# A change to a kernel

A Trainium2 kernel in raw Bass. Each change is traced through the code before it is run; then its result is given, and at the end why.

## The inputs

From the reference program:

~~~python
D_MODEL = 1024
BATCH = 1
SEQ = 1024
DEPTH = 1
N_HEADS = 8
HEAD_DIM = 64
ATTN_WIDTH = N_HEADS * HEAD_DIM
IDX_HEADS = 8
IDX_DIM = 64
INDEX_TOPK_MAX = 256
CONV_WIDTH = 512
CONV_GROUPS = 8
CONV_K = 3
N_BRANCHES = 2
D_FF = 2816
FFN_CONV_K = 3
Q_BLOCK = 64
EPS = 1e-6
kernel_name = "hybrid_gated_dsa_shortconv_convffn"
SPLIT_SIZES = (
    ATTN_WIDTH,
    ATTN_WIDTH,
    ATTN_WIDTH,
    IDX_HEADS * IDX_DIM,
    IDX_DIM,
    IDX_HEADS,
    CONV_WIDTH,
    CONV_WIDTH,
    CONV_WIDTH,
    N_BRANCHES * D_MODEL,
)
IN_COLS = sum(SPLIT_SIZES)
_drawn_inputs = setup_inputs
def setup_inputs(seed: int = 0) -> dict:
    key = jax.random.key(seed)
    ks = jax.random.split(key, 16)
    f32 = jnp.float32
    def nrm(k, shape, scale):
        return jax.random.normal(k, shape, f32) * scale
    return {
        "x": jax.random.normal(ks[0], (BATCH, SEQ, D_MODEL), f32),
        "norm_mix_g": 1.0 + nrm(ks[1], (DEPTH, D_MODEL), 0.02),
        "w_in": nrm(ks[2], (DEPTH, D_MODEL, IN_COLS), D_MODEL ** -0.5),
        "b_gate": nrm(ks[3], (DEPTH, N_BRANCHES * D_MODEL), 0.02),
        "w_attn_out": nrm(ks[4], (DEPTH, ATTN_WIDTH, D_MODEL), ATTN_WIDTH ** -0.5),
        "conv_w": nrm(ks[5], (DEPTH, CONV_K, CONV_WIDTH), CONV_K ** -0.5),
        "w_conv_out": nrm(ks[6], (DEPTH, CONV_WIDTH, D_MODEL), CONV_WIDTH ** -0.5),
        "w_o": nrm(ks[7], (DEPTH, D_MODEL, D_MODEL), D_MODEL ** -0.5),
        "norm_ffn_g": 1.0 + nrm(ks[8], (DEPTH, D_MODEL), 0.02),
        "w_up": nrm(ks[9], (DEPTH, D_MODEL, 2 * D_FF), D_MODEL ** -0.5),
        "ffn_conv_w": nrm(ks[10], (DEPTH, FFN_CONV_K, 2 * D_FF), FFN_CONV_K ** -0.5),
        "w_down": nrm(ks[11], (DEPTH, D_FF, D_MODEL), D_FF ** -0.5),
        "norm_final_g": 1.0 + nrm(ks[12], (D_MODEL,), 0.02),
    }
def setup_inputs(seed=0):
    import zlib
    import numpy as np
    out = dict(_drawn_inputs(seed))
    spreads = {}
    factors = {'b_gate': 8.0, 'norm_ffn_g': 4.434, 'norm_final_g': 2.894}
    for name, (base, spread) in spreads.items():
        noise = np.random.default_rng([zlib.crc32(name.encode()), seed]).standard_normal(out[name].shape)
        drawn = base * np.exp(spread * noise) if base else spread * noise
        out[name] = __import__('jax').numpy.asarray(drawn.astype(out[name].dtype))
    for name, factor in factors.items():
        out[name] = (out[name] * factor).astype(out[name].dtype)
    return out
~~~

## The kernel

This version passes the check below. Parts that the changes do not touch are left out, as marked.

~~~python
from contextlib import ExitStack, contextmanager
import numpy as np
import concourse.bass as bass
from concourse import mybir
P = 128
D = 1024
S = 1024
DT = D // P
ST = S // P
NH = 8
HD = 64
PT_ = NH * HD // P
CW = 512
CT = CW // P
FF = 2816
FT = FF // P
TOPK = 256
EPS = 1e-6
HALF = 512
Q0, K0, V0 = 0, 512, 1024
IQ0, IK0, IW0 = 1536, 2048, 2112
CH0, CB0, CC0, G0 = 2120, 2632, 3144, 3656
PAIRS = ST * PT_
C_IKW = 0
C_IQ = 1
C_CONV = 5
C_GROUP = 17
C_Q = 29
C_K = 33
C_V = 37
C_GA = 41
C_AO = 49
C_WO = 53
C_FF = 61
N_CHUNKS = 127
T_GMIX, T_GFFN, T_GFIN, T_BIAS = 0, 8, 16, 24
T_CONV = 40
T_FCONV = T_CONV + 3 * CT
N_CONST = T_FCONV + 3 * 2 * FT
TAKEN = -3e38
ACAUSAL = -1e38
UNCHOSEN = -2e38
MASKED = -1e30
def mask_at(t):
    return P * t * (t + 1) // 2
def wide(w):
    return w // PT_ >= 4
def s_names(w):
    return [("s", w, 0), ("s", w, 1)] if wide(w) else [("s", w)]
def pt_names(w):
    return [("pt", w, 0), ("pt", w, 1)] if wide(w) else [("pt", w, 0)]
def tickets():
    order = ["n0_sum", "n0_bc", "ikw", *[("iq", p) for p in range(PT_)], "iw_tok"]
    order += [("dots", t, h) for t in range(2, ST) for h in range(NH)]
    order += [("conv", n) for n in range(3 * CT)]
    for j in range(4):
        order += [("gc", 2 * j), ("gc", 2 * j + 1), ("co", 2 * j), ("co", 2 * j + 1)]
    order += [("q", p) for p in range(PT_)] + [("k", p) for p in range(PT_)]
    order += [("v", 0)]
    for p in range(1, PT_):
        order += [("v", p), ("vt", p - 1)]
    order += [("ga", 0), ("vt", PT_ - 1)] + [("ga", e) for e in range(1, DT)]
    order += s_names(0) + s_names(1)
    for w in range(PAIRS + 1):
        if w < PAIRS:
            order += pt_names(w)
        if w + 2 < PAIRS:
            order += s_names(w + 2)
        if w >= 1:
            order += [("o", w - 1)]
    order += [("ao", e) for e in range(DT)] + [("wo", e) for e in range(DT)]
    order += ["n1_sum", "n1_bc"]
    order += [("up", 0, m) for m in range(4)]
    for g in range(1, FT // 2):
        order += [("up", g, m) for m in range(4)] + [("dn", g - 1, e) for e in range(DT)]
    order += [("dn", FT // 2 - 1, e) for e in range(DT)]
    order += ["n2_sum", "n2_bc"]
    return {name: n for n, name in enumerate(order)}
def build(nc, xT, wts, consts, outT, bc_dram, ga_dram):
    f32, f32r = mybir.dt.float32, mybir.dt.float32r
    ALU, ACT = mybir.AluOpType, mybir.ActivationFunctionType
    ds = bass.ds
    U = tickets()
    scale = float(HD) ** -0.5
    iw_scale = float(NH) ** -0.5 * float(HD) ** -0.5
    KB = 1024
    base = 16512
    X = base
    Q = X + 64 * KB
    M = Q + 80 * KB
    W = M + 18 * KB
    G = W + 28 * KB
    Z = G + 8 * KB
    def at(name, shape, dt, where):
        return nc.alloc_sbuf_tensor_at(name, [P, *shape], dt, offset=where)
# ... lines 96 to 100 left out
    ident = at("ident", [P], f32, Z + 1024)
    ones = at("ones", [P], f32, Z + 1536)
    small = at("small", [64], f32, Z + 2048)
    iw_tok = at("iw_tok", [ST, NH], f32, Z + 2304)
    att_small = at("att_small", [4, 4], f32, Z + 2560)
    top8 = at("top8", [8], f32, Z + 2624)
    xn_hi = at("xn_hi", [DT, S], f32r, X)
    xn_lo = at("xn_lo", [DT, S], f32r, X + 32 * KB)
    x_in = at("x_in", [DT, S], f32, Q)
# ... lines 110 to 122 left out
    q_raw = at("q_raw", [PT_, S], f32, Q)
    k_hi = at("k_hi", [PT_, S], f32r, Q + 16 * KB)
    k_lo = at("k_lo", [PT_, S], f32r, Q + 32 * KB)
    v_hi = at("v_hi", [ST, NH * HD], f32r, Q + 48 * KB)
    v_lo = at("v_lo", [ST, NH * HD], f32r, Q + 64 * KB)
    mask = at("mask", [ST * (ST + 1) // 2 * P], f32, M)
    probs = at("probs", [2, 2, S], f32, X)
    qs_hi = at("qs_hi", [2, PT_, P], f32r, X + 16 * KB)
    qs_lo = at("qs_lo", [2, PT_, P], f32r, X + 20 * KB)
    pt_hi = at("pt_hi", [2, ST, 2 * P], f32r, X + 32 * KB)
    pt_lo = at("pt_lo", [2, ST, 2 * P], f32r, X + 48 * KB)
    at_hi = at("at_hi", [PT_, S], f32r, X + 32 * KB)
    at_lo = at("at_lo", [PT_, S], f32r, X + 48 * KB)
    gate_in = at("gate_in", [2, 2, S], f32, M)
# ... lines 137 to 145 left out
    with ctx:
        pair = [ctx.enter_context(nc.psum_tensor(f"pair{i}", [P, S], f32)) for i in range(4)]
        def sem(name):
            return ctx.enter_context(nc.semaphore(name))
# ... lines 150 to 153 left out
        out_ready = sem("out_ready")
# ... lines 155 to 167 left out
        ga_stored = [sem("ga_stored0"), sem("ga_stored1")]
        k_staged, k_lo_done, v_staged, v_lo_done = sem("k_staged"), sem("k_lo_done"), sem("v_staged"), sem("v_lo_done")
        qs_hi_done, qs_lo_done = sem("qs_hi_done"), sem("qs_lo_done")
        exp_done, recip_done, probs_done = sem("exp_done"), sem("recip_done"), sem("probs_done")
        pt_hi_done, at_hi_done, at_lo_done = sem("pt_hi_done"), sem("at_hi_done"), sem("at_lo_done")
        gate_loaded = [sem("gate_loaded0"), sem("gate_loaded1")]
        merged, mg_hi_done, mg_lo_done = sem("merged"), sem("mg_hi_done"), sem("mg_lo_done")
# ... lines 175 to 178 left out
        block = ctx.enter_context(nc.Block())
        def wait_output(eng, name, more=0):
            eng.wait_ge(out_ready, U[name] + 1 + more)
        def wait_evacuated(eng, name, laps=0):
            eng.wait_ge(evacuated[U[name] % 4], U[name] // 4 + 1 + laps)
        def psum(name):
            return pair[U[name] % 4]
        def freed(name):
            return evacuated[U[name] % 4]
        def logits_of(w, a):
            n = (w // PT_ + 1) * P
            return (("s", w, a), slice(0, n)) if wide(w) else (("s", w), slice(a * HALF, a * HALF + n))
        last_of = [("ikw")] + [("iq", p) for p in range(PT_)] + [("conv", n) for n in range(12)]
        for j in range(4):
            last_of += [("gc", 2 * j), ("gc", 2 * j + 1), ("co", 2 * j + 1)]
        last_of += [("q", p) for p in range(4)] + [("k", p) for p in range(4)] + [("v", p) for p in range(4)]
# ... lines 195 to 201 left out
        def _(sp):
            def load_chunk(c, lap=None):
                if c >= 3:
                    sp.wait_ge(w_lo_done, c - 2 + (0 if lap is None else 12 * lap))
                src = wts[c] if lap is None else wts[ds(c + 12 * lap, 1)].rearrange("a p n -> p (a n)")
                sp.dma_start(w_raw[:, c % 3].rearrange("p a b -> p (a b)"), src).then_inc(w_loaded[c % 3], 16)
# ... lines 208 to 210 left out
            for c in range(C_AO + 5):
# ... lines 212 to 218 left out
                if 0 <= e < DT:
                    wait_evacuated(sp, ("ga", e))
                    sp.dma_start(ga_dram[e], stage[:, e % 2]).then_inc(ga_stored[e % 2], 16)
            wait_evacuated(sp, s_names(PAIRS - 1)[-1])
            for n in range(2):
                sp.wait_ge(bc_stored[n], 16 * DT // 2)
                sp.wait_ge(ga_stored[n], 16 * DT // 2)
            for e in range(DT):
                if e >= 2:
                    sp.wait_ge(merged, e - 1)
                sp.dma_start(gate_in[:, e % 2, 0], ga_dram[e]).then_inc(gate_loaded[e % 2], 16)
                sp.dma_start(gate_in[:, e % 2, 1], bc_dram[e]).then_inc(gate_loaded[e % 2], 16)
                if e == 1:
                    wait_evacuated(sp, ("o", PAIRS - 1))
                    for d in range(DT):
                        sp.dma_start(h[:, d], xT[d]).then_inc(x_loaded[d], 16)
            for c in range(C_AO + 5, C_FF + 6):
                load_chunk(c)
# ... lines 237 to 239 left out
            for d in range(DT):
                sp.wait_ge(out_scaled, d + 1)
                sp.dma_start(outT[d], nrm_x[:, d % 2]).then_inc(out_stored[d % 2], 16)
            for n in range(2):
                sp.wait_ge(out_stored[n], 16 * DT // 2)
        @block.tensor
        def _(pe):
            def take_pair(name, more=0, laps=0):
                if U[name] >= 4:
                    pe.wait_ge(evacuated[U[name] % 4], U[name] // 4 + laps)
            def three(out, w_h, w_l, x_h, x_l, first, last):
                nc.tensor.matmul(out, w_h, x_h, start=first, stop=False)
                nc.tensor.matmul(out, w_h, x_l, start=False, stop=False)
                return nc.tensor.matmul(out, w_l, x_h, start=False, stop=last)
            def product(name, slot, blocks, x_h, x_l, each_k=None):
                for half in range(2):
                    cols = slice(half * HALF, (half + 1) * HALF)
                    for n, b in enumerate(blocks):
                        if each_k is not None and half == 0:
                            each_k(n)
                        last = three(psum(name)[:, cols], w_hi[:, slot, b], w_lo[:, slot, b],
                                     x_h(n)[:, cols], x_l(n)[:, cols], n == 0, n == len(blocks) - 1)
                last.then_inc(out_ready, 1)
            def chunk(c, names, x_h, x_l, each_k=None, lap=None, laps_psum=0):
                pe.wait_ge(w_lo_done, c + 1 + (0 if lap is None else 12 * lap))
                per = 8 // len(names)
                for n, name in enumerate(names):
                    take_pair(name, laps=laps_psum)
                    product(name, c % 2, range(n * per, (n + 1) * per), x_h, x_l, each_k)
# ... lines 269 to 285 left out
            def from_xn():
                return (lambda k: xn_hi[:, k]), (lambda k: xn_lo[:, k])
# ... lines 288 to 323 left out
            def v_transposes(p):
                take_pair(("vt", p))
                wait_evacuated(pe, ("v", p))
                for t in range(ST):
                    last = nc.tensor.transpose(psum(("vt", p))[:, t * P:(t + 1) * P],
                                               stage[:, 0, t * P:(t + 1) * P], ident[:])
                last.then_inc(out_ready, 1)
            for p in range(PT_):
                chunk(C_V + p, [("v", p)], *from_xn())
# ... lines 333 to 335 left out
            v_transposes(PT_ - 1)
            for e in range(1, DT):
                chunk(C_GA + e, [("ga", e)], *from_xn())
            def logits(w):
                t, p = divmod(w, PT_)
                pe.wait_ge(qs_lo_done, t + 1)
                for name in s_names(w):
                    take_pair(name)
                for a in range(2):
                    r = slice(HD * a, HD * a + HD)
                    name, c = logits_of(w, a)
                    for k0 in range(0, (t + 1) * P, HALF):
                        k1 = min(k0 + HALF, (t + 1) * P)
                        last = three(psum(name)[:, c.start + k0:c.start + k1],
                                     qs_hi[r, t % 2, p], qs_lo[r, t % 2, p],
                                     k_hi[r, p, k0:k1], k_lo[r, p, k0:k1], True, True)
                    if wide(w) or a == 1:
                        last.then_inc(out_ready, 1)
            def transpose_probs(w):
                for b, name in enumerate(pt_names(w)):
                    take_pair(name)
                    for a in range(2):
                        pe.wait_ge(probs_done, 2 * w + a + 1)
                        for kb in range(4 * b, min(4 * b + 4, w // PT_ + 1)):
                            col = (2 * (kb - 4 * b) + a) * P
                            last = nc.tensor.transpose(psum(name)[:, col:col + P],
                                                       probs[:, w % 2, a, kb * P:(kb + 1) * P], ident[:])
                    last.then_inc(out_ready, 1)
            def probs_times_v(w):
                t, p = divmod(w, PT_)
                take_pair(("o", w))
                for name in pt_names(w):
                    wait_evacuated(pe, name)
                for kb in range(t + 1):
                    last = three(psum(("o", w))[:, 0:2 * P], v_hi[:, kb, p * P:(p + 1) * P],
                                 v_lo[:, kb, p * P:(p + 1) * P], pt_hi[:, w % 2, kb], pt_lo[:, w % 2, kb],
                                 kb == 0, kb == t)
                last.then_inc(out_ready, 1)
            pe.wait_ge(k_lo_done, PT_)
            pe.wait_ge(v_lo_done, PT_)
            logits(0)
            logits(1)
            for w in range(PAIRS + 1):
                if w < PAIRS:
                    transpose_probs(w)
                if w + 2 < PAIRS:
                    logits(w + 2)
                if w >= 1:
                    probs_times_v(w - 1)
            for j in range(4):
                chunk(C_AO + j, [("ao", 2 * j), ("ao", 2 * j + 1)], lambda k: at_hi[:, k], lambda k: at_lo[:, k],
                      each_k=(lambda k: pe.wait_ge(at_lo_done, k + 1)) if j == 0 else None)
            for e in range(DT):
                chunk(C_WO + e, [("wo", e)], lambda k: mg_hi[:, k], lambda k: mg_lo[:, k],
                      each_k=(lambda k: pe.wait_ge(mg_lo_done, k + 1)) if e == 0 else None)
            norm(1)
            def up(g, c, more=None, laps=0):
                for m in range(4):
                    chunk(c + m, [("up", g, m)], lambda k: xm_hi[:, k], lambda k: xm_lo[:, k],
                          each_k=(lambda k: pe.wait_ge(norm_lo, DT + k + 1)) if g == 0 and m == 0 else None,
                          lap=more, laps_psum=laps)
            def down(g, c, more=None, laps=0):
                pe.wait_ge(u_lo_done, 2 * g + 2 + (0 if more is None else 4 * more))
                for n in range(2):
                    chunk(c + n, [("dn", g, 4 * n + e) for e in range(4)],
                          lambda k: u_hi[:, g % 2, k], lambda k: u_lo[:, g % 2, k], lap=more, laps_psum=laps)
# ... lines 402 to 409 left out
        def _(act):
            A = nc.scalar
            def split(c, lap=None):
                act.wait_ge(w_loaded[c % 3], 16 * (c // 3 + 1) + (0 if lap is None else 64 * lap))
                if c >= 2:
                    wait_output(act, last_of[c - 2], 0 if lap is None else 24 * lap)
                A.copy(w_hi[:, c % 2], w_raw[:, c % 3]).then_inc(w_hi_done, 1)
            def norm(n, src, arrived):
                for d in range(DT):
                    arrived(d)
                    if DT * n + d >= 2:
                        act.wait_ge(acc_done, DT * n + d - 1)
                    A.activation(stage[:, d % 2], src[:, d], ACT.Square).then_inc(square_done, 1)
                act.wait_ge(var_done, n + 1)
                A.activation(small[:, 8:16], small[:, 0:8], ACT.Sqrt).then_inc(sqrt_done, 1)
            def norm_split(n, hi):
                for d in range(DT):
                    act.wait_ge(scaled_done, DT * n + d + 1)
                    A.copy(hi[:, d], nrm_x[:, d % 2]).then_inc(norm_hi, 1)
            def after(c):
                split(c + 2)
# ... lines 431 to 455 left out
            def conv_hi(p):
                act.wait_ge(conv_step, 5 * (p + 1))
                A.copy(cv_hi[:, p], conv_b[:, p]).then_inc(conv_hi_done, 1)
# ... lines 459 to 502 left out
            def v_split(p):
                wait_output(act, ("vt", p))
                src = psum(("vt", p))[:].rearrange("p (t c) -> p t c", c=P)
                if p:
                    act.wait_ge(v_lo_done, p)
                A.copy(stage[:, 1], psum(("vt", p))[:]).then_inc(v_staged, 1)
                A.copy(v_hi[:, :, p * P:(p + 1) * P], src).then_inc(freed(("vt", p)), 1)
# ... lines 510 to 519 left out
            for e in range(DT):
# ... lines 521 to 528 left out
                A.activation(stage[:, e % 2], psum(("ga", e))[:], ACT.Sigmoid,
                             bias=const[:, T_BIAS + e:T_BIAS + e + 1]).then_inc(freed(("ga", e)), 1)
                after(C_GA + e)
            def q_split(t):
                if t == 0:
                    wait_output(act, ("ga", DT - 1))
                else:
                    wait_output(act, s_names(PT_ * (t - 1))[-1])
                A.copy(qs_hi[:, t % 2], q_raw[:, :, t * P:(t + 1) * P]).then_inc(qs_hi_done, 1)
            def exponentials(w, a):
                n = (w // PT_ + 1) * P
                x = probs[:, w % 2, a, 0:n]
                wait_evacuated(act, logits_of(w, a)[0])
                k = 2 * (w % 2) + a
                A.activation(x, x, ACT.Exp, scale=-1.0, bias=att_small[:, 0, k:k + 1],
                             accum_out=att_small[:, 1, k:k + 1]).then_inc(exp_done, 1)
            def probs_hi(w, b):
                n = 2 * P * (min(4 * b + 4, w // PT_ + 1) - 4 * b)
                name = ("pt", w, b)
                wait_output(act, name)
                if w >= 2:
                    wait_output(act, ("o", w - 2))
                A.copy(pt_hi[:, w % 2, 4 * b:4 * b + n // (2 * P)], psum(name)[:, 0:n]).then_inc(pt_hi_done, 1)
            def outputs(w):
                t, p = divmod(w, PT_)
                name = ("o", w)
                wait_output(act, name)
                cols = slice(t * P, (t + 1) * P)
                A.copy(q_raw[0:HD, p, cols], psum(name)[0:HD, 0:P])
                A.copy(q_raw[HD:P, p, cols], psum(name)[HD:P, P:2 * P]).then_inc(freed(name), 1)
            q_split(0)
            exponentials(0, 0)
            exponentials(0, 1)
            for w in range(PAIRS + 2):
                if w >= 2:
                    outputs(w - 2)
                if w < PAIRS:
                    probs_hi(w, 0)
                if w + 1 < PAIRS:
                    exponentials(w + 1, 0)
                if w < PAIRS and wide(w):
                    probs_hi(w, 1)
                if w + 1 < PAIRS:
                    exponentials(w + 1, 1)
                if w % PT_ == 1 and w // PT_ + 1 < ST:
                    q_split(w // PT_ + 1)
            wait_evacuated(act, ("o", PAIRS - 1))
            for p in range(PT_):
                A.copy(at_hi[:, p], q_raw[:, p]).then_inc(at_hi_done, 1)
            for e in range(DT):
                act.wait_ge(merged, e + 1)
                A.copy(mg_hi[:, e], stage[:, e % 2]).then_inc(mg_hi_done, 1)
                if e % 2:
                    after(C_AO + e // 2)
            def h_ready(e):
                wait_evacuated(act, ("wo", e))
                if e == 0:
                    act.wait_ge(mg_lo_done, DT)
# ... lines 587 to 596 left out
            def tap2(g, m, col, more=0, laps=0, wait_slot=True):
                wait_output(act, ("up", g, m), more)
                A.activation(ff_t[:, m], psum(("up", g, m))[:], ACT.Copy, scale=const[:, col]).then_inc(tap2_done, 1)
# ... lines 600 to 619 left out
            def ffn_hi(g, a, groups, j):
                act.wait_ge(ff_done, 2 * groups + a + 1)
                A.copy(u_hi[:, g % 2, a], ff_t[:, 2 * a + 1]).then_inc(u_hi_done, 1)
# ... lines 623 to 640 left out
        def _(pool):
            G_ = nc.gpsimd
            def lo(c, lap=None):
                pool.wait_ge(w_hi_done, c + 1 + (0 if lap is None else 12 * lap))
                G_.tensor_tensor(w_lo[:, c % 2], w_raw[:, c % 3], w_hi[:, c % 2].bitcast(f32),
                                 ALU.subtract).then_inc(w_lo_done, 1)
# ... lines 647 to 690 left out
            def v_lo_part(p):
                pool.wait_ge(v_staged, p + 1)
                wait_evacuated(pool, ("vt", p))
                G_.tensor_tensor(v_lo[:, :, p * P:(p + 1) * P],
                                 stage[:, 1].rearrange("p (t c) -> p t c", c=P),
                                 v_hi[:, :, p * P:(p + 1) * P].bitcast(f32), ALU.subtract).then_inc(v_lo_done, 1)
            for p in range(PT_):
                lo(C_V + p + 2)
# ... lines 699 to 701 left out
            v_lo_part(PT_ - 1)
            for c in range(C_GA + 3, C_AO + 2):
                lo(c)
            for v in range(2 * PAIRS):
                w, a = divmod(v, 2)
                x = probs[:, w % 2, a, 0:(w // PT_ + 1) * P]
                k = 2 * (w % 2) + a
                pool.wait_ge(recip_done, v + 1)
                G_.tensor_scalar(x, x, att_small[:, 2, k:k + 1], None, ALU.mult).then_inc(probs_done, 1)
            for c in range(C_AO + 2, C_FF + 6):
                lo(c)
            def u_lo_part(g, a, n):
                pool.wait_ge(u_hi_done, n)
                G_.tensor_tensor(u_lo[:, g % 2, a], ff_t[:, 2 * a + 1], u_hi[:, g % 2, a].bitcast(f32),
                                 ALU.subtract).then_inc(u_lo_done, 1)
            u_lo_part(0, 0, 1)
            u_lo_part(0, 1, 2)
# ... lines 719 to 728 left out
        def _(dve):
            V = nc.vector
            steps = {}
            def step(s, ins):
                steps[s.name] = steps.get(s.name, 0) + 1
                ins.then_inc(s, 1)
                dve.wait_ge(s, steps[s.name])
            def accumulate(n, d):
                dve.wait_ge(square_done, DT * n + d + 1)
                if DT * n + d:
                    dve.wait_ge(acc_done, DT * n + d)
                if d == 0:
                    if n:
                        wait_output(dve, f"n{n - 1}_sum")
                    V.tensor_copy(nrm_acc[:], stage[:, 0]).then_inc(acc_done, 1)
                else:
                    V.tensor_tensor(nrm_acc[:], nrm_acc[:], stage[:, d % 2], ALU.add).then_inc(acc_done, 1)
# ... lines 746 to 770 left out
                def low(d):
                    dve.wait_ge(norm_hi, DT * n + d + 1)
                    V.tensor_tensor(lo_[:, d], nrm_x[:, d % 2], hi[:, d].bitcast(f32),
                                    ALU.subtract).then_inc(norm_lo, 1)
# ... lines 775 to 829 left out
            def choose(t):
                score = mask[:, mask_at(t):mask_at(t + 1)]
                V.tensor_scalar(score, score, UNCHOSEN, MASKED, ALU.is_gt, ALU.mult).then_inc(mask_done, 1)
            def convolve(p):
                for n in range(3):
                    wait_evacuated(dve, ("conv", 3 * p + n))
                def tap(k):
                    return const[:, T_CONV + k * CT + p:T_CONV + k * CT + p + 1]
                u, y, b = conv_c[:, p], conv_h[:, p], conv_b[:, p]
                step(conv_step, V.tensor_tensor(u, u, y, ALU.mult))
                step(conv_step, V.tensor_scalar(y, u, tap(2), None, ALU.mult))
                step(conv_step, V.scalar_tensor_tensor(y[:, 1:S], u[:, 0:S - 1], tap(1), y[:, 1:S], ALU.mult, ALU.add))
                step(conv_step, V.scalar_tensor_tensor(y[:, 2:S], u[:, 0:S - 2], tap(0), y[:, 2:S], ALU.mult, ALU.add))
                step(conv_step, V.tensor_tensor(b, b, y, ALU.mult))
            ROUNDS = TOPK // 8
# ... lines 845 to 855 left out
            for t in range(5, ST):
                topk_rounds(t, ROUNDS)
                choose(t)
            dve.wait_ge(mask_done, ST - 2)
            def q_split(t):
                dve.wait_ge(qs_hi_done, t + 1)
                V.tensor_tensor(qs_lo[:, t % 2], q_raw[:, :, t * P:(t + 1) * P], qs_hi[:, t % 2].bitcast(f32),
                                ALU.subtract).then_inc(qs_lo_done, 1)
            def masked_max(w, a):
                t = w // PT_
                n = (t + 1) * P
                name, cols = logits_of(w, a)
                wait_output(dve, name)
                if w >= 2:
                    wait_output(dve, pt_names(w - 2)[-1])
                k = 2 * (w % 2) + a
                ins = V.tensor_tensor_reduce(out=probs[:, w % 2, a, 0:n], in0=psum(name)[:, cols],
                                             in1=mask[:, mask_at(t):mask_at(t + 1)], scale=-scale, scalar=3e38,
                                             op0=ALU.add, op1=ALU.min, accum_out=att_small[:, 0, k:k + 1])
                if wide(w) or a == 1:
                    ins.then_inc(freed(name), 1)
            def reciprocal(w, a):
                k = 2 * (w % 2) + a
                dve.wait_ge(exp_done, 2 * w + a + 1)
                V.reciprocal(att_small[:, 2, k:k + 1], att_small[:, 1, k:k + 1]).then_inc(recip_done, 1)
            pt_seen = [0]
            def probs_lo(w, b):
                n = 2 * P * (min(4 * b + 4, w // PT_ + 1) - 4 * b)
                blocks = slice(4 * b, 4 * b + n // (2 * P))
                name = ("pt", w, b)
                pt_seen[0] += 1
                dve.wait_ge(pt_hi_done, pt_seen[0])
                V.tensor_tensor(pt_lo[:, w % 2, blocks], psum(name)[:, 0:n], pt_hi[:, w % 2, blocks].bitcast(f32),
                                ALU.subtract).then_inc(freed(name), 1)
            q_split(0)
            for a in range(2):
                masked_max(0, a)
            for a in range(2):
                reciprocal(0, a)
            for w in range(PAIRS):
                more = w + 1 < PAIRS
                if more:
                    masked_max(w + 1, 0)
                    if not wide(w + 1):
                        masked_max(w + 1, 1)
                probs_lo(w, 0)
                if more:
                    if wide(w + 1):
                        masked_max(w + 1, 1)
                    reciprocal(w + 1, 0)
                if wide(w):
                    probs_lo(w, 1)
                if more:
                    reciprocal(w + 1, 1)
                if w % PT_ == 1 and w // PT_ + 1 < ST:
                    q_split(w // PT_ + 1)
            for p in range(PT_):
                dve.wait_ge(at_hi_done, p + 1)
                V.tensor_tensor(at_lo[:, p], q_raw[:, p], at_hi[:, p].bitcast(f32), ALU.subtract).then_inc(at_lo_done, 1)
            def merge_lo(e):
                dve.wait_ge(mg_hi_done, e + 1)
                V.tensor_tensor(mg_lo[:, e], stage[:, e % 2], mg_hi[:, e].bitcast(f32),
                                ALU.subtract).then_inc(mg_lo_done, 1)
            for e in range(DT):
                wait_output(dve, ("ao", e))
# ... lines 921 to 930 left out
            def add_to_h(name, e, more=0):
                wait_output(dve, name, more)
                V.tensor_tensor(h[:, e], psum(name)[:], h[:, e], ALU.add).then_inc(freed(name), 1)
# ... lines 934 to 941 left out
            def conv_taps(g, m, groups, i=None):
                j = 0 if i is None else i
                base_col = T_FCONV + 12 * g + 3 * m
                def tap(k):
                    return const[:, base_col + k:base_col + k + 1] if i is None else const[:, ds(base_col + k + 24 * i, 1)]
                t, src = ff_t[:, m], psum(("up", g, m))
                dve.wait_ge(tap2_done, 4 * groups + m + 1)
                V.scalar_tensor_tensor(t[:, 1:S], src[:, 0:S - 1], tap(1), t[:, 1:S], ALU.mult,
                                       ALU.add).then_inc(tap1_done, 1)
                dve.wait_ge(tap1_done, 4 * groups + m + 1)
                V.scalar_tensor_tensor(t[:, 2:S], src[:, 0:S - 2], tap(0), t[:, 2:S], ALU.mult,
                                       ALU.add).then_inc(freed(("up", g, m)), 1)
            def gate_times_value(g, a, groups, i=None):
                j = 0 if i is None else i
                dve.wait_ge(silu_done, 2 * groups + a + 1)
                wait_evacuated(dve, ("up", g, 2 * a + 1), 6 * j)
                V.tensor_tensor(ff_t[:, 2 * a + 1], ff_t[:, 2 * a + 1], stage[:, a], ALU.mult).then_inc(ff_done, 1)
            def ffn_group(g, i=None):
                groups = g if i is None else g + 2 * i
                conv_taps(g, 0, groups, i)
                conv_taps(g, 1, groups, i)
                gate_times_value(g, 0, groups, i)
                conv_taps(g, 2, groups, i)
                conv_taps(g, 3, groups, i)
                gate_times_value(g, 1, groups, i)
# ... lines 967 to 987 left out
    def cols(w, c0):
        return w[:, c0:c0 + P].reshape(-1, P, P).transpose(1, 0, 2)
# ... lines 990 to 996 left out
    def two(w, j):
        return np.concatenate([cols(w, (2 * j) * P), cols(w, (2 * j + 1) * P)], axis=1)
# ... lines 999 to 1005 left out
    def up(g):
        return [cols(w_up, c) for a in range(2) for c in ((2 * g + a) * P, FF + (2 * g + a) * P)]
    def down(g):
        rows = w_down[2 * g * P:(2 * g + 2) * P]
        return [np.concatenate([cols(rows, (4 * n + e) * P) for e in range(4)], axis=1) for n in range(2)]
# ... lines 1011 to 1015 left out
def kernel(**inputs):
# ... lines 1017 to 1022 left out
    def per_channel(v):
        return v.reshape(-1, P).T
# ... lines 1025 to 1032 left out
    ins = [nc.dram_tensor(n, v.shape, f32, kind="ExternalInput").ap() for n, v in arrays.items()]
    out = nc.dram_tensor("outT_dram", (DT, P, S), f32, kind="ExternalOutput").ap()
    bc_dram = nc.dram_tensor("bc_dram", (DT, P, S), f32, kind="Internal").ap()
    ga_dram = nc.dram_tensor("ga_dram", (DT, P, S), f32, kind="Internal").ap()
# ... lines 1037 to 1041 left out
~~~

## The check

Each version is built for the chip and then run in the instruction-level simulator with its race detector on. The run must end, and the outputs must be finite and agree with the reference within bounds. A version can fail by a data race, a semaphore race, a deadlock, NaN or inf, wrong values, a read of memory that it has not written, or a refusal by the build. The simulator fills memory that was never written with NaN and refuses most reads of bytes that still belong to an earlier tile.

## Change 1, to the kernel above

~~~diff
--- before.py
+++ after.py
@@ -48,7 +48,7 @@
 def s_names(w):
     return [("s", w, 0), ("s", w, 1)] if wide(w) else [("s", w)]
 def pt_names(w):
-    return [("pt", w, 0), ("pt", w, 1)] if wide(w) else [("pt", w, 0)]
+    return [("pt", w, 0), ("pt", w, 1)] if wide(w) else [("pt", w)]
 def tickets():
     order = ["n0_sum", "n0_bc", "ikw", *[("iq", p) for p in range(PT_)], "iw_tok"]
     order += [("dots", t, h) for t in range(2, ST) for h in range(NH)]
@@ -62,12 +62,13 @@
     order += [("ga", 0), ("vt", PT_ - 1)] + [("ga", e) for e in range(1, DT)]
     order += s_names(0) + s_names(1)
     for w in range(PAIRS + 1):
-        if w < PAIRS:
-            order += pt_names(w)
-        if w + 2 < PAIRS:
-            order += s_names(w + 2)
+        t, p = divmod(w, PT_)
+        a, b = (pt_names(w) if w < PAIRS else []), (s_names(w + 2) if w + 2 < PAIRS else [])
+        order += a[:1] + b[:1] + a[1:] + b[1:]
         if w >= 1:
             order += [("o", w - 1)]
+        if p == PT_ - 1:
+            order += [("sums", t)]
     order += [("ao", e) for e in range(DT)] + [("wo", e) for e in range(DT)]
     order += ["n1_sum", "n1_bc"]
     order += [("up", 0, m) for m in range(4)]
@@ -102,8 +103,10 @@
     ones = at("ones", [P], f32, Z + 1536)
     small = at("small", [64], f32, Z + 2048)
     iw_tok = at("iw_tok", [ST, NH], f32, Z + 2304)
-    att_small = at("att_small", [4, 4], f32, Z + 2560)
-    top8 = at("top8", [8], f32, Z + 2624)
+    negmax = at("negmax", [4], f32, Z + 2560)
+    sums = at("sums", [2, NH], f32, Z + 2592)
+    top8 = at("top8", [8], f32, Z + 2656)
+    recips = at("recips", [2, NH], f32, Z + 2688)
     xn_hi = at("xn_hi", [DT, S], f32r, X)
     xn_lo = at("xn_lo", [DT, S], f32r, X + 32 * KB)
     x_in = at("x_in", [DT, S], f32, Q)
@@ -129,8 +132,10 @@
     probs = at("probs", [2, 2, S], f32, X)
     qs_hi = at("qs_hi", [2, PT_, P], f32r, X + 16 * KB)
     qs_lo = at("qs_lo", [2, PT_, P], f32r, X + 20 * KB)
-    pt_hi = at("pt_hi", [2, ST, 2 * P], f32r, X + 32 * KB)
-    pt_lo = at("pt_lo", [2, ST, 2 * P], f32r, X + 48 * KB)
+    rc_wide = at("rc_wide", [2, PT_, P], f32, X + 24 * KB)
+    rc_tok = at("rc_tok", [2, PT_, P], f32, X + 28 * KB)
+    pt_hi = at("pt_hi", [2, ST, 2, P], f32r, X + 32 * KB)
+    pt_lo = at("pt_lo", [2, ST, 2, P], f32r, X + 48 * KB)
     at_hi = at("at_hi", [PT_, S], f32r, X + 32 * KB)
     at_lo = at("at_lo", [PT_, S], f32r, X + 48 * KB)
     gate_in = at("gate_in", [2, 2, S], f32, M)
@@ -168,7 +173,8 @@
         ga_stored = [sem("ga_stored0"), sem("ga_stored1")]
         k_staged, k_lo_done, v_staged, v_lo_done = sem("k_staged"), sem("k_lo_done"), sem("v_staged"), sem("v_lo_done")
         qs_hi_done, qs_lo_done = sem("qs_hi_done"), sem("qs_lo_done")
-        exp_done, recip_done, probs_done = sem("exp_done"), sem("recip_done"), sem("probs_done")
+        exp_done, recip_done = sem("exp_done"), sem("recip_done")
+        rc_widened, at_scaled = sem("rc_widened"), sem("at_scaled")
         pt_hi_done, at_hi_done, at_lo_done = sem("pt_hi_done"), sem("at_hi_done"), sem("at_lo_done")
         gate_loaded = [sem("gate_loaded0"), sem("gate_loaded1")]
         merged, mg_hi_done, mg_lo_done = sem("merged"), sem("mg_hi_done"), sem("mg_lo_done")
@@ -188,6 +194,9 @@
         def logits_of(w, a):
             n = (w // PT_ + 1) * P
             return (("s", w, a), slice(0, n)) if wide(w) else (("s", w), slice(a * HALF, a * HALF + n))
+        def transposed(w, a):
+            n = (w // PT_ + 1) * P
+            return (("pt", w, a), slice(0, n)) if wide(w) else (("pt", w), slice(a * HALF, a * HALF + n))
         last_of = [("ikw")] + [("iq", p) for p in range(PT_)] + [("conv", n) for n in range(12)]
         for j in range(4):
             last_of += [("gc", 2 * j), ("gc", 2 * j + 1), ("co", 2 * j + 1)]
@@ -336,30 +345,30 @@
             v_transposes(PT_ - 1)
             for e in range(1, DT):
                 chunk(C_GA + e, [("ga", e)], *from_xn())
-            def logits(w):
+            def logits(w, a):
                 t, p = divmod(w, PT_)
-                pe.wait_ge(qs_lo_done, t + 1)
-                for name in s_names(w):
+                r = slice(HD * a, HD * a + HD)
+                name, c = logits_of(w, a)
+                if a == 0:
+                    pe.wait_ge(qs_lo_done, t + 1)
+                if wide(w) or a == 0:
                     take_pair(name)
-                for a in range(2):
-                    r = slice(HD * a, HD * a + HD)
-                    name, c = logits_of(w, a)
-                    for k0 in range(0, (t + 1) * P, HALF):
-                        k1 = min(k0 + HALF, (t + 1) * P)
-                        last = three(psum(name)[:, c.start + k0:c.start + k1],
-                                     qs_hi[r, t % 2, p], qs_lo[r, t % 2, p],
-                                     k_hi[r, p, k0:k1], k_lo[r, p, k0:k1], True, True)
-                    if wide(w) or a == 1:
-                        last.then_inc(out_ready, 1)
-            def transpose_probs(w):
-                for b, name in enumerate(pt_names(w)):
+                for k0 in range(0, (t + 1) * P, HALF):
+                    k1 = min(k0 + HALF, (t + 1) * P)
+                    last = three(psum(name)[:, c.start + k0:c.start + k1],
+                                 qs_hi[r, t % 2, p], qs_lo[r, t % 2, p],
+                                 k_hi[r, p, k0:k1], k_lo[r, p, k0:k1], True, True)
+                if wide(w) or a == 1:
+                    last.then_inc(out_ready, 1)
+            def transpose_probs(w, a):
+                name, c = transposed(w, a)
+                if wide(w) or a == 0:
                     take_pair(name)
-                    for a in range(2):
-                        pe.wait_ge(probs_done, 2 * w + a + 1)
-                        for kb in range(4 * b, min(4 * b + 4, w // PT_ + 1)):
-                            col = (2 * (kb - 4 * b) + a) * P
-                            last = nc.tensor.transpose(psum(name)[:, col:col + P],
-                                                       probs[:, w % 2, a, kb * P:(kb + 1) * P], ident[:])
+                pe.wait_ge(exp_done, 2 * w + a + 1)
+                for kb in range(w // PT_ + 1):
+                    last = nc.tensor.transpose(psum(name)[:, c.start + kb * P:c.start + (kb + 1) * P],
+                                               probs[:, w % 2, a, kb * P:(kb + 1) * P], ident[:])
+                if wide(w) or a == 1:
                     last.then_inc(out_ready, 1)
             def probs_times_v(w):
                 t, p = divmod(w, PT_)
@@ -368,20 +377,37 @@
                     wait_evacuated(pe, name)
                 for kb in range(t + 1):
                     last = three(psum(("o", w))[:, 0:2 * P], v_hi[:, kb, p * P:(p + 1) * P],
-                                 v_lo[:, kb, p * P:(p + 1) * P], pt_hi[:, w % 2, kb], pt_lo[:, w % 2, kb],
-                                 kb == 0, kb == t)
+                                 v_lo[:, kb, p * P:(p + 1) * P],
+                                 pt_hi[:, w % 2, kb].rearrange("p a q -> p (a q)"),
+                                 pt_lo[:, w % 2, kb].rearrange("p a q -> p (a q)"), kb == 0, kb == t)
+                last.then_inc(out_ready, 1)
+            def reciprocals(t):
+                name = ("sums", t)
+                take_pair(name)
+                pe.wait_ge(rc_widened, t + 1)
+                for p in range(PT_):
+                    last = nc.tensor.transpose(psum(name)[:, p * P:(p + 1) * P], rc_wide[:, t % 2, p], ident[:])
                 last.then_inc(out_ready, 1)
             pe.wait_ge(k_lo_done, PT_)
             pe.wait_ge(v_lo_done, PT_)
-            logits(0)
-            logits(1)
+            for w in range(2):
+                for a in range(2):
+                    logits(w, a)
             for w in range(PAIRS + 1):
-                if w < PAIRS:
-                    transpose_probs(w)
-                if w + 2 < PAIRS:
-                    logits(w + 2)
+                if w < PAIRS and wide(w):
+                    for a in range(2):
+                        transpose_probs(w, a)
+                        if w + 2 < PAIRS:
+                            logits(w + 2, a)
+                elif w < PAIRS:
+                    for a in range(2):
+                        transpose_probs(w, a)
+                    for a in range(2):
+                        logits(w + 2, a)
                 if w >= 1:
                     probs_times_v(w - 1)
+                if w % PT_ == PT_ - 1:
+                    reciprocals(w // PT_)
             for j in range(4):
                 chunk(C_AO + j, [("ao", 2 * j), ("ao", 2 * j + 1)], lambda k: at_hi[:, k], lambda k: at_lo[:, k],
                       each_k=(lambda k: pe.wait_ge(at_lo_done, k + 1)) if j == 0 else None)
@@ -536,19 +562,21 @@
                     wait_output(act, s_names(PT_ * (t - 1))[-1])
                 A.copy(qs_hi[:, t % 2], q_raw[:, :, t * P:(t + 1) * P]).then_inc(qs_hi_done, 1)
             def exponentials(w, a):
-                n = (w // PT_ + 1) * P
-                x = probs[:, w % 2, a, 0:n]
+                t, p = divmod(w, PT_)
+                x = probs[:, w % 2, a, 0:(t + 1) * P]
                 wait_evacuated(act, logits_of(w, a)[0])
-                k = 2 * (w % 2) + a
-                A.activation(x, x, ACT.Exp, scale=-1.0, bias=att_small[:, 0, k:k + 1],
-                             accum_out=att_small[:, 1, k:k + 1]).then_inc(exp_done, 1)
-            def probs_hi(w, b):
-                n = 2 * P * (min(4 * b + 4, w // PT_ + 1) - 4 * b)
-                name = ("pt", w, b)
+                if t >= 2 and p == 0 and a == 0:
+                    act.wait_ge(recip_done, t - 1)
+                k, c = 2 * (w % 2) + a, 2 * p + a
+                A.activation(x, x, ACT.Exp, scale=-1.0, bias=negmax[:, k:k + 1],
+                             accum_out=sums[:, t % 2, c:c + 1]).then_inc(exp_done, 1)
+            def probs_hi(w, a):
+                name, c = transposed(w, a)
                 wait_output(act, name)
-                if w >= 2:
+                if w >= 2 and a == 0:
                     wait_output(act, ("o", w - 2))
-                A.copy(pt_hi[:, w % 2, 4 * b:4 * b + n // (2 * P)], psum(name)[:, 0:n]).then_inc(pt_hi_done, 1)
+                A.copy(pt_hi[:, w % 2, 0:w // PT_ + 1, a],
+                       psum(name)[:, c].rearrange("p (k q) -> p k q", q=P)).then_inc(pt_hi_done, 1)
             def outputs(w):
                 t, p = divmod(w, PT_)
                 name = ("o", w)
@@ -556,23 +584,30 @@
                 cols = slice(t * P, (t + 1) * P)
                 A.copy(q_raw[0:HD, p, cols], psum(name)[0:HD, 0:P])
                 A.copy(q_raw[HD:P, p, cols], psum(name)[HD:P, P:2 * P]).then_inc(freed(name), 1)
+            def reciprocals(t):
+                wait_output(act, ("sums", t))
+                if t >= 2:
+                    act.wait_ge(at_scaled, t - 1)
+                A.copy(rc_tok[:, t % 2].rearrange("p a b -> p (a b)"),
+                       psum(("sums", t))[:, 0:PT_ * P]).then_inc(freed(("sums", t)), 1)
             q_split(0)
-            exponentials(0, 0)
-            exponentials(0, 1)
+            for w in range(2):
+                for a in range(2):
+                    exponentials(w, a)
             for w in range(PAIRS + 2):
                 if w >= 2:
                     outputs(w - 2)
+                    if (w - 2) % PT_ == PT_ - 1:
+                        reciprocals((w - 2) // PT_)
                 if w < PAIRS:
-                    probs_hi(w, 0)
-                if w + 1 < PAIRS:
-                    exponentials(w + 1, 0)
-                if w < PAIRS and wide(w):
-                    probs_hi(w, 1)
-                if w + 1 < PAIRS:
-                    exponentials(w + 1, 1)
-                if w % PT_ == 1 and w // PT_ + 1 < ST:
+                    for a in range(2):
+                        probs_hi(w, a)
+                if w + 2 < PAIRS:
+                    for a in range(2):
+                        exponentials(w + 2, a)
+                if w % PT_ == 0 and w // PT_ + 1 < ST:
                     q_split(w // PT_ + 1)
-            wait_evacuated(act, ("o", PAIRS - 1))
+            act.wait_ge(at_scaled, ST)
             for p in range(PT_):
                 A.copy(at_hi[:, p], q_raw[:, p]).then_inc(at_hi_done, 1)
             for e in range(DT):
@@ -702,12 +737,23 @@
             v_lo_part(PT_ - 1)
             for c in range(C_GA + 3, C_AO + 2):
                 lo(c)
-            for v in range(2 * PAIRS):
-                w, a = divmod(v, 2)
-                x = probs[:, w % 2, a, 0:(w // PT_ + 1) * P]
-                k = 2 * (w % 2) + a
-                pool.wait_ge(recip_done, v + 1)
-                G_.tensor_scalar(x, x, att_small[:, 2, k:k + 1], None, ALU.mult).then_inc(probs_done, 1)
+            def widen(t):
+                pool.wait_ge(recip_done, t + 1)
+                if t >= 2:
+                    wait_output(pool, ("sums", t - 2))
+                G_.tensor_copy(rc_wide[:, t % 2].rearrange("p a (b c) -> p (a b) c", c=HD),
+                               recips[:, t % 2].unsqueeze(2).to_broadcast([P, NH, HD])).then_inc(rc_widened, 1)
+            def scale_outputs(t):
+                wait_evacuated(pool, ("sums", t))
+                for p in range(PT_):
+                    wait_evacuated(pool, ("o", PT_ * t + p))
+                x = q_raw[:, :, t * P:(t + 1) * P]
+                G_.tensor_tensor(x, x, rc_tok[:, t % 2], ALU.mult).then_inc(at_scaled, 1)
+            for t in range(ST):
+                widen(t)
+                if t:
+                    scale_outputs(t - 1)
+            scale_outputs(ST - 1)
             for c in range(C_AO + 2, C_FF + 6):
                 lo(c)
             def u_lo_part(g, a, n):
@@ -867,48 +913,39 @@
                 name, cols = logits_of(w, a)
                 wait_output(dve, name)
                 if w >= 2:
-                    wait_output(dve, pt_names(w - 2)[-1])
+                    wait_output(dve, transposed(w - 2, a)[0])
                 k = 2 * (w % 2) + a
                 ins = V.tensor_tensor_reduce(out=probs[:, w % 2, a, 0:n], in0=psum(name)[:, cols],
                                              in1=mask[:, mask_at(t):mask_at(t + 1)], scale=-scale, scalar=3e38,
-                                             op0=ALU.add, op1=ALU.min, accum_out=att_small[:, 0, k:k + 1])
+                                             op0=ALU.add, op1=ALU.min, accum_out=negmax[:, k:k + 1])
                 if wide(w) or a == 1:
                     ins.then_inc(freed(name), 1)
-            def reciprocal(w, a):
-                k = 2 * (w % 2) + a
-                dve.wait_ge(exp_done, 2 * w + a + 1)
-                V.reciprocal(att_small[:, 2, k:k + 1], att_small[:, 1, k:k + 1]).then_inc(recip_done, 1)
-            pt_seen = [0]
-            def probs_lo(w, b):
-                n = 2 * P * (min(4 * b + 4, w // PT_ + 1) - 4 * b)
-                blocks = slice(4 * b, 4 * b + n // (2 * P))
-                name = ("pt", w, b)
-                pt_seen[0] += 1
-                dve.wait_ge(pt_hi_done, pt_seen[0])
-                V.tensor_tensor(pt_lo[:, w % 2, blocks], psum(name)[:, 0:n], pt_hi[:, w % 2, blocks].bitcast(f32),
-                                ALU.subtract).then_inc(freed(name), 1)
+            def probs_lo(w, a):
+                name, c = transposed(w, a)
+                blocks = slice(0, w // PT_ + 1)
+                dve.wait_ge(pt_hi_done, 2 * w + a + 1)
+                ins = V.tensor_tensor(pt_lo[:, w % 2, blocks, a],
+                                      psum(name)[:, c].rearrange("p (k q) -> p k q", q=P),
+                                      pt_hi[:, w % 2, blocks, a].bitcast(f32), ALU.subtract)
+                if wide(w) or a == 1:
+                    ins.then_inc(freed(name), 1)
             q_split(0)
-            for a in range(2):
-                masked_max(0, a)
-            for a in range(2):
-                reciprocal(0, a)
+            for w in range(2):
+                for a in range(2):
+                    masked_max(w, a)
             for w in range(PAIRS):
-                more = w + 1 < PAIRS
-                if more:
-                    masked_max(w + 1, 0)
-                    if not wide(w + 1):
-                        masked_max(w + 1, 1)
-                probs_lo(w, 0)
-                if more:
-                    if wide(w + 1):
-                        masked_max(w + 1, 1)
-                    reciprocal(w + 1, 0)
-                if wide(w):
-                    probs_lo(w, 1)
-                if more:
-                    reciprocal(w + 1, 1)
-                if w % PT_ == 1 and w // PT_ + 1 < ST:
-                    q_split(w // PT_ + 1)
+                t, p = divmod(w, PT_)
+                if p == PT_ - 1:
+                    dve.wait_ge(exp_done, NH * (t + 1))
+                    if t >= 2:
+                        dve.wait_ge(rc_widened, t - 1)
+                    V.reciprocal(recips[:, t % 2], sums[:, t % 2]).then_inc(recip_done, 1)
+                for a in range(2):
+                    probs_lo(w, a)
+                    if w + 2 < PAIRS:
+                        masked_max(w + 2, a)
+                if p == 0 and t + 1 < ST:
+                    q_split(t + 1)
             for p in range(PT_):
                 dve.wait_ge(at_hi_done, p + 1)
                 V.tensor_tensor(at_lo[:, p], q_raw[:, p], at_hi[:, p].bitcast(f32), ALU.subtract).then_inc(at_lo_done, 1)
~~~

### Trace

1. Hunks in order.
 - `pt_names`: a narrow w has one name, `("pt", w)`.
 - `tickets`: interleaves pt and s names and adds `("sums", t)` after each w with p = 3.
 - SBUF: `negmax`, `sums`, `top8`, `recips` at Z+2560 and up; `rc_wide`, `rc_tok` at X+24 KB and X+28 KB; `pt_hi`/`pt_lo` become [2, ST, 2, P].
 - Semaphores: `probs_done` goes, `rc_widened` and `at_scaled` come. `transposed` is new.
 - PE: `logits` and `transpose_probs` work per (w, a); `reciprocals(t)` is added.
 - ACT: exponentials run two pairs ahead, sums are kept per t, `reciprocals(t)` copies PSUM to `rc_tok`, and `q_split` moves.
 - Pool: `widen` and `scale_outputs` replace the multiply on `probs`.
 - DVE: one reciprocal per t, `probs_lo` per a, and masked maxima two pairs ahead.

2. Space. `negmax` takes 2560 to 2576, `sums` 2592 to 2656, `top8` 2656 to 2688, `recips` 2688 to 2752. They are disjoint; the left-out allocations cannot be compared. `rc_wide` is 2·4·128·4 = 4096 bytes, X+24 KB to 28 KB, and `rc_tok` ends at 32 KB, where `pt_hi` begins. `xn_hi` lay there. The first `rc_wide` write follows `recip_done`, exponentials and logits, all after the gate matmuls that read `xn_hi`. Matmuls complete in program order by the Trainium skill's "TensorE: Matmul & The Clock Gate", so this closes.

3. Do tickets match PE issue order? Narrow w = 3: tickets pt3, s5, o2, sums0; PE does transposes (3,0), (3,1), logits (5,0), (5,1), `probs_times_v(2)`, `reciprocals(0)`. At w = 15: pt15, s17_0, s17_1, o14, sums3, issued likewise. At w = 16: pt16_0, s18_0, pt16_1, s18_1, o15; the wide branch alternates likewise. At w = 31: pt31_0, pt31_1, o30, sums7, then o31. The orders agree.

4. Are `sums` and `recips` overwritten early? `sums[:, t % 2]` is rewritten at t = 2 after `recip_done` ≥ 1. DVE first waits `exp_done` ≥ 8·(t+1), for t = 0 all eight sums. `recips` at t = 2 waits `rc_widened` ≥ 1. `rc_wide` at t = 2 waits for the output of sums0, and `rc_tok` for `at_scaled` ≥ 1. Each reuse has its wait.

5. `probs` and `negmax`: `masked_max(w + 2, a)` waits on `transposed(w, a)[0]`; that transpose followed a PE wait on `exp_done` ≥ 2w+a+1. The old values have then been consumed. `pt_hi` slot w % 2 is rewritten after `("o", w - 2)`; ACT does a = 0 first, so a = 1 inherits that wait.

6. PSUM banks. Could ACT in `probs_hi(w, 1)` meet DVE in `probs_lo(w, 0)`? A narrow half starts at column 512·a, which is another 2 KiB bank; wide halves sit on separate tickets. Both readers wait for the full ticket output. No collision.

7. `q_split` at w = 0 for t = 1, at w = 4 for t = 2: ACT waits for s4, which PE issues at w = 2, after all logits of t = 0. logits(8) comes at PE w = 6, after DVE's split at w = 4. No cycle and no overwrite.

8. Operands of the new work: Pool reads and writes only SBUF, and the ScalarE copy takes PSUM to SBUF. `rc_wide` column 64·head + c, transposed per p, gives the reciprocal of head 2p + a on partition 64a + c, matching how `outputs` fills `q_raw`. `at_hi` waits `at_scaled` ≥ 8, so Pool has finished every column block.

9. The new ticket's evacuation, narrow case. Let sums0 = U. Then pt4 = U+1, s6 = U+2, o3 = U+3, pt5 = U+4. `take_pair(pt5)` needs sums0 evacuated. ACT does that at loop w = 5: `outputs(w - 2)` = outputs(3), then `reciprocals(0)`. outputs(3) needs o3 = U+3, issued by PE before pt5. o3 itself needs o2 = U-1, freed at ACT w = 4. exponentials(6) at ACT w = 4 needs s6 freed, which DVE does at w = 4. It advances.

10. Same question at the first wide boundary. Let sums3 = V, issued at the end of PE w = 15.
 - w = 16 is wide since 16 // 4 = 4.
 - pt16_0 = V+1, s18_0 = V+2, pt16_1 = V+3, s18_1 = V+4, o15 = V+5.
 - V+1 needs s17_0 (V-3), freed by DVE at w = 15. V+2 needs s17_1 (V-2), likewise. V+3 needs o14 (V-1), freed by ACT outputs(14) at w = 16.
 - V+4 is `logits(18, 1)`: `pe.wait_ge(evacuated[U[name] % 4], U[name] // 4 + laps)` counts every earlier ticket of that slot, sums3 included.

11. Who frees sums3? Only ACT's `reciprocals(3)`, by `then_inc(freed(("sums", t)), 1)`. It stands under `if (w - 2) % PT_ == PT_ - 1` at ACT w = 17, behind `outputs(15)`. outputs(15) begins with `wait_output(act, ("o", 15))`, needing `out_ready` ≥ V+6. PE raises that count in `probs_times_v(15)`, placed after `logits(18, 1)` in the w = 16 trip.

12. Could another increment satisfy either wait? The next ticket on V's slot after sums3 is V+4 itself, so no later evacuation can stand in. `out_ready` rises once per PE ticket and stops at V+4, with V+3 the last issued, below V+6. ACT is already held earlier in fact: at w = 16 it finishes both `probs_hi`, then `exponentials(18, 1)` waits for s18_1 to be evacuated by DVE, which waits for its output. Either way `reciprocals(3)` is unreachable. PE waits on ACT and ACT on PE, independent of timing.

13. Is anything met sooner? Up to w = 15 narrow tickets advance: s17_0 needs s16_0, s17_1 needs s16_1, o14 needs o13, and sums3 needs pt15, all freed without needing later PE work. `rc_widened` ≥ 4 needs Pool's widen(3), after scale_outputs(1), whose inputs are evacuated by ACT w = 9; then scale_outputs(2) follows widen(3). No earlier stop or race appears.

14. Weighing: steps 2 to 8 found no race, bad operand or wrong layout in printed lines. The wait cycle of steps 10 to 12 holds on every schedule, since five tickets run from sums3 to o15 over four slots. The forecast is a deadlock at PE's `logits(18, 1)`.

Verdict before the run: it deadlocks (chance of passing: 3 in 100).

### Result

The version deadlocked.

~~~text
DeadlockException: Deadlock detected!
simulate(): machine quiescent with 22 timeline(s) still parked — deadlock:
  core 0 I-254: parked on SemWait { wait: SyncWait { sync_type: semaphore, id: 117, ant_name: Some("evacuated2"), wait_mode: sem_ge_imm, wait_value: Some(59), wait_reg: None }, receive_overhead_ns: 0 }
  core 0 I-3784: parked on SemWait { wait: SyncWait { sync_type: semaphore, id: 117, ant_name: Some("evacuated2"), wait_mode: sem_ge_imm, wait_value: Some(41), wait_reg: None }, receive_overhead_ns: 29 }
  core 0 I-7000: parked on SemWait { wait: SyncWait { sync_type: semaphore, id: 117, ant_name: Some("evacuated2"), wait_mode: sem_ge_imm, wait_value: Some(42), wait_reg: None }, receive_overhead_ns: 8 }
[cut]
~~~

## Trying a fix

Steps 10 to 12 found it. On `evacuated2`, 41 is PE's `take_pair` for s18_1 (ticket 166), awaiting sums3 (ticket 162); 42 is ACT's `exponentials(18, 1)`; 59 is SP's wait on s31_1. The message is cut. `reciprocals(3)` must precede o15; the `h` load likely also needs `at_scaled`.

~~~diff
--- before.py
+++ after.py
@@ -239,5 +239,5 @@
                 sp.dma_start(gate_in[:, e % 2, 1], bc_dram[e]).then_inc(gate_loaded[e % 2], 16)
                 if e == 1:
-                    wait_evacuated(sp, ("o", PAIRS - 1))
+                    sp.wait_ge(at_scaled, ST)
                     for d in range(DT):
                         sp.dma_start(h[:, d], xT[d]).then_inc(x_loaded[d], 16)
@@ -598,6 +598,6 @@
                 if w >= 2:
                     outputs(w - 2)
-                    if (w - 2) % PT_ == PT_ - 1:
-                        reciprocals((w - 2) // PT_)
+                    if w % PT_ == 0:
+                        reciprocals(w // PT_ - 1)
                 if w < PAIRS:
                     for a in range(2):
~~~

ACT now frees sums3 at w = 16 after outputs(14), needing only ticket 162, before PE asks for 166. Trips 4, 8 to 32 cover t = 0 to 7, and each `at_scaled` wait concerns work two tiles back. Left-out `h` likely covers `rc_tok`, which Pool reads after o31 is evacuated; `at_scaled` ≥ 8 closes that and implies the replaced wait. Left-out allocations near `recips` remain the main risk. Chance of passing: 84 in 100.

The patched version passed the check.

The check passed, so the wait cycle is cured and attention runs to its end. `reciprocals(t)` only moves up one trip. The forecast's "needing only ticket 162" is false: `act.wait_ge(at_scaled, t - 1)` also waits for Pool. The `sp.wait_ge(at_scaled, ST)` hunk rests on a guess at left-out `h`, was not tested alone, and holds the `h` load until Pool's last scaling. The patched version was not run on a chip.

## Why change 1 failed

PE takes a PSUM pair only after the ticket four places earlier is evacuated: `pe.wait_ge(evacuated[U[name] % 4], U[name] // 4 + laps)`. This rule comes from the code. Before the change there was no sums ticket: each attention ticket was evacuated by work that needed neither the output of the next ticket on its pair nor any output issued after it.

A chip would hang too: these are the program's own waits, and the Trainium skill's "Debugging Trainium Hangs" lists unsatisfiable semaphore waits as a cause (not run).

The trace in hindsight. The forecast was right. Steps 10 to 12 decided it, and step 12 correctly places ACT's actual stop before `outputs(15)`. The result bears out step 9 for the sums0 slot, since the run got past it to ticket 166. The trace did not examine SP's `wait_evacuated(sp, ("o", PAIRS - 1))` before the `h` load. `scale_outputs(7)` can still be reading `rc_tok` and updating `q_raw` after that wait. The address of `h` is left out, so a race there is unproved, and the deadlock would have hidden one; the patched version waits on `at_scaled`. Step 14 miscounts: sums3 to o15 are tickets 162 to 167, six with both ends. What decides is that s18_1 comes four places after sums3 and o15 five.

To carry over. When a ticket is added to a rotation of four PSUM pairs, find the ticket four places later and check that the engine evacuating the new one can do so without, directly or through another engine, the output of that later ticket or of any issued after it, especially where the number of tickets per trip changes. Check the three tickets before the new one likewise, since the next ticket on their pairs now comes one place sooner.
